# Tensor engine: how the input-projection and output-projection row units wait for their split activation operands (hT and mg)

A Trainium2 kernel in raw Bass, reviewed for correctness before it was run.

## The reference

~~~python
import jax, jax.numpy as jnp
from jax import lax
import numpy as np
D_MODEL = 1024
BATCH = 1
SEQ = 1024
DEPTH = 2
CHUNK = 64
HEAD_DIM = 64
A_HEADS = 8
A_LEFT_CHUNKS = 8
A_MAX_REL = 256
B_Q_HEADS = 8
B_KV_HEADS = 2
B_GROUP = B_Q_HEADS // B_KV_HEADS
B_WINDOW = 128
B_LEFT_CHUNKS = B_WINDOW // CHUNK - 1
ROPE_THETA = 10000.0
RMS_EPS = 1e-6
WIDTH_A = A_HEADS * HEAD_DIM
WIDTH_B = B_Q_HEADS * HEAD_DIM
KV_WIDTH_B = B_KV_HEADS * HEAD_DIM
SPLITS = (WIDTH_A, WIDTH_A, WIDTH_A, WIDTH_A, WIDTH_B, KV_WIDTH_B, KV_WIDTH_B, WIDTH_B, D_MODEL, D_MODEL)
D_IN = sum(SPLITS)
kernel_name = "hybrid_chunked_relbias_swa_sink_gated_merge"
def rmsnorm(x, g):
    xf = x.astype(jnp.float32)
    y = xf * lax.rsqrt(jnp.mean(xf * xf, axis=-1, keepdims=True) + RMS_EPS)
    return (y * g.astype(jnp.float32)).astype(x.dtype)
def rope(t, pos):
    half = t.shape[-1] // 2
    inv_freq = ROPE_THETA ** (-jnp.arange(half, dtype=jnp.float32) / half)
    ang = pos.astype(jnp.float32)[..., None] * inv_freq
    cos = jnp.cos(ang)[:, :, None, :]
    sin = jnp.sin(ang)[:, :, None, :]
    tf = t.astype(jnp.float32)
    t1, t2 = tf[..., :half], tf[..., half:]
    return jnp.concatenate([t1 * cos - t2 * sin, t2 * cos + t1 * sin], axis=-1).astype(t.dtype)
def chunk_band(t, left):
    b, s = t.shape[0], t.shape[1]
    n = s // CHUNK
    tc = t.reshape((b, n, CHUNK) + t.shape[2:])
    tp = jnp.pad(tc, [(0, 0), (left, 0)] + [(0, 0)] * (tc.ndim - 2))
    idx = jnp.arange(n)[:, None] + jnp.arange(left + 1)[None, :]
    band = tp[:, idx]
    return band.reshape((b, n, (left + 1) * CHUNK) + t.shape[2:])
def band_valid(n, left):
    ok = (jnp.arange(n)[:, None] - left + jnp.arange(left + 1)[None, :]) >= 0
    return jnp.repeat(ok, CHUNK, axis=1)
def chunked_relbias_attention(q, k, v, table):
    b, s, h, d = q.shape
    n = s // CHUNK
    band = (A_LEFT_CHUNKS + 1) * CHUNK
    qc = q.reshape(b, n, CHUNK, h, d)
    kb = chunk_band(k, A_LEFT_CHUNKS)
    vb = chunk_band(v, A_LEFT_CHUNKS)
    scores = jnp.einsum('bnqhd,bnkhd->bhnqk', qc, kb, preferred_element_type=jnp.float32) * (d ** -0.5)
    rel = A_LEFT_CHUNKS * CHUNK + jnp.arange(CHUNK)[:, None] - jnp.arange(band)[None, :]
    rel_idx = jnp.clip(rel, -A_MAX_REL, A_MAX_REL) + A_MAX_REL
    bias = table.astype(jnp.float32)[:, rel_idx]
    scores = scores + bias[None, :, None, :, :]
    valid = band_valid(n, A_LEFT_CHUNKS)
    scores = jnp.where(valid[None, None, :, None, :], scores, -jnp.inf)
    p = jax.nn.softmax(scores, axis=-1).astype(v.dtype)
    out = jnp.einsum('bhnqk,bnkhd->bnqhd', p, vb)
    return out.reshape(b, s, h * d)
def sliding_window_sink_gqa(q, k, v, sink):
    b, s, h, d = q.shape
    n = s // CHUNK
    band = (B_LEFT_CHUNKS + 1) * CHUNK
    qc = q.reshape(b, n, CHUNK, B_KV_HEADS, B_GROUP, d)
    kb = chunk_band(k, B_LEFT_CHUNKS)
    vb = chunk_band(v, B_LEFT_CHUNKS)
    scores = jnp.einsum('bnqhgd,bnshd->bhgnqs', qc, kb, preferred_element_type=jnp.float32) * (d ** -0.5)
    valid = band_valid(n, B_LEFT_CHUNKS)
    scores = jnp.where(valid[None, None, None, :, None, :], scores, -jnp.inf)
    sk = sink.astype(jnp.float32).reshape(B_KV_HEADS, B_GROUP)
    sk = jnp.broadcast_to(sk[None, :, :, None, None, None], scores.shape[:-1] + (1,))
    p = jax.nn.softmax(jnp.concatenate([scores, sk], axis=-1), axis=-1)[..., :band].astype(v.dtype)
    out = jnp.einsum('bhgnqs,bnshd->bnqhgd', p, vb)
    return out.reshape(b, s, h * d)
def setup_inputs(seed: int = 0) -> dict:
    key = jax.random.key(seed)
    ks = jax.random.split(key, 10)
    x = jax.random.normal(ks[0], (BATCH, SEQ, D_MODEL), jnp.float32)
    offsets = jax.random.randint(ks[1], (BATCH,), 0, 100000, dtype=jnp.int32)
    positions = offsets[:, None] + jnp.arange(SEQ, dtype=jnp.int32)[None, :]
    norm_g = 1.0 + 0.05 * jax.random.normal(ks[2], (DEPTH, D_MODEL), jnp.float32)
    w_in = jax.random.normal(ks[3], (DEPTH, D_MODEL, D_IN), jnp.float32) * D_MODEL ** -0.5
    rel_bias = 0.5 * jax.random.normal(ks[4], (DEPTH, A_HEADS, 2 * A_MAX_REL + 1), jnp.float32)
    sinks = 0.5 * jax.random.normal(ks[5], (DEPTH, B_Q_HEADS), jnp.float32)
    w_a_out = jax.random.normal(ks[6], (DEPTH, WIDTH_A, D_MODEL), jnp.float32) * WIDTH_A ** -0.5
    w_b_out = jax.random.normal(ks[7], (DEPTH, WIDTH_B, D_MODEL), jnp.float32) * WIDTH_B ** -0.5
    w_out = jax.random.normal(ks[8], (DEPTH, D_MODEL, D_MODEL), jnp.float32) * D_MODEL ** -0.5
    final_g = 1.0 + 0.05 * jax.random.normal(ks[9], (D_MODEL,), jnp.float32)
    return {"x": x, "positions": positions, "norm_g": norm_g, "w_in": w_in,
            "rel_bias": rel_bias, "sinks": sinks, "w_a_out": w_a_out,
            "w_b_out": w_b_out, "w_out": w_out, "final_g": final_g}
def reference(x, positions, norm_g, w_in, rel_bias, sinks, w_a_out, w_b_out, w_out, final_g):
    b, s, _ = x.shape
    split_idx = [int(i) for i in np.cumsum(SPLITS)[:-1]]
    for l in range(DEPTH):
        h = rmsnorm(x, norm_g[l])
        proj = jnp.einsum('bsd,de->bse', h, w_in[l])
        qa, ka, va, za, qb, kb, vb, zb, ga, gb = jnp.split(proj, split_idx, axis=-1)
        ya = chunked_relbias_attention(qa.reshape(b, s, A_HEADS, HEAD_DIM),
                                       ka.reshape(b, s, A_HEADS, HEAD_DIM),
                                       va.reshape(b, s, A_HEADS, HEAD_DIM), rel_bias[l])
        ya = jnp.einsum('bse,ed->bsd', ya * jax.nn.silu(za), w_a_out[l])
        qbr = rope(qb.reshape(b, s, B_Q_HEADS, HEAD_DIM), positions)
        kbr = rope(kb.reshape(b, s, B_KV_HEADS, HEAD_DIM), positions)
        yb = sliding_window_sink_gqa(qbr, kbr, vb.reshape(b, s, B_KV_HEADS, HEAD_DIM), sinks[l])
        yb = jnp.einsum('bse,ed->bsd', yb * jax.nn.silu(zb), w_b_out[l])
        merged = jax.nn.sigmoid(ga) * ya + jax.nn.sigmoid(gb) * yb
        x = x + jnp.einsum('bsd,de->bse', merged, w_out[l])
    return rmsnorm(x, final_g)
_drawn_inputs = setup_inputs
def setup_inputs(seed=0):
    import zlib
    import numpy as np
    out = dict(_drawn_inputs(seed))
    spreads = {}
    factors = {'norm_g': 6.359, 'sinks': 8.0}
    for name, (base, spread) in spreads.items():
        noise = np.random.default_rng([zlib.crc32(name.encode()), seed]).standard_normal(out[name].shape)
        drawn = base * np.exp(spread * noise) if base else spread * noise
        out[name] = __import__('jax').numpy.asarray(drawn.astype(out[name].dtype))
    for name, factor in factors.items():
        out[name] = (out[name] * factor).astype(out[name].dtype)
    return out
~~~

## The kernel before

This version passed the check below.

Parts that the change does not touch are left out, as marked.

~~~python
from contextlib import ExitStack
import concourse.bass as bass
import numpy as np
from concourse import mybir
from concourse.bass import ds
F32 = mybir.dt.float32
F32R = mybir.dt.float32r
I32 = mybir.dt.int32
ACT = mybir.ActivationFunctionType
ALU = mybir.AluOpType
P = 128
DEPTH = 2
SEQ = 1024
D = 1024
CHUNK = 64
HD = 64
HEADS = 8
A_LEFT = 4
B_LEFT = 1
A_MAX_REL = 256
WIDTH = HEADS * HD
KV_HEADS = 2
KVW = KV_HEADS * HD
D_IN = 4 * WIDTH + WIDTH + 2 * KVW + WIDTH + 2 * D
HALF = HD // 2
ROPE_THETA = 10000.0
EPS = 1e-6
SCALE = HD ** -0.5
BIG = 1e30
KC = D // P
ST = SEQ // P
HP = HEADS // 2
COL = dict(zip(("qA", "kA", "vA", "zA", "qB", "kB", "vB", "zB", "gA", "gB"),
               np.cumsum([0, WIDTH, WIDTH, WIDTH, WIDTH, WIDTH, KVW, KVW, WIDTH, D]).tolist()))
N_B = 6
N_V = 4
N_T = 8
N_Z = 8
N_M = 3 * KC
N_O = KC
W_B, W_V = 0, N_B
W_T = W_V + N_V
W_Z = W_T + N_T
W_M = W_Z + N_Z
W_O = W_M + N_M
NW = W_O + N_O
SLOTS = 4
RAW = 2
UB, UV, UT = 6, 4, 8
NU = UB + UV + UT
TILES = 2 * ST
SPLIT0, X_NEW0, O_DONE0, ZY0, SILU0, SIG0, MM0 = 2, 4, 1, 1, 2, 4, 6
TAB_STEPS = 17
PI2 = (6.25, 135 / 2 ** 12, 237 / 2 ** 20)
PI2 += (2 * np.pi - sum(PI2),)
STAGES = {
# ... lines 57 to 64 left out
def pipeline(eng, name, l, which, stages):
# ... lines 66 to 70 left out
    with eng.Fori(1, HP) as it:
        for s in range(TILES):
            for stage, lag in order:
                if s >= lag:
                    stages[stage](l, which, it, s - lag)
                else:
                    stages[stage](l, which, it - 1, s - lag + TILES)
    for s in range(TILES, TILES + max(lag for _, lag in order)):
# ... lines 79 to 81 left out
def build(nc, x, positions, norm_g, w_in, rel_bias, sinks, w_a_out, w_b_out, w_out, final_g,
          rope_freq, out):
    ctx = ExitStack()
    with ctx:
# ... lines 86 to 88 left out
        def sem(name):
            return ctx.enter_context(nc.semaphore(name))
        def scratch(name, shape, dt):
            return nc.dram_tensor(name, shape, dt, kind="Internal").ap()
        hT_hi = at("hT_hi", [P, KC, SEQ], F32R, 0)
        hT_lo = at("hT_lo", [P, KC, SEQ], F32R, 32)
        mg_hi = at("mg_hi", [P, KC, SEQ], F32R, 0)
        mg_lo = at("mg_lo", [P, KC, SEQ], F32R, 32)
        xt = at("xt", [P, ST, D], F32, 64)
        xs = at("xs", [P, ST, D], F32, 96)
# ... lines 99 to 104 left out
        PT = {"A": 2, "B": 4}
# ... lines 106 to 109 left out
        SW = (A_LEFT + 1) * P
# ... lines 111 to 150 left out
        TW = 2 * A_MAX_REL + 1
        table = at("table", [DEPTH * HEADS, TW], F32, 177)
        EXT = SW + P - 1
        ext = at("ext", [DEPTH * HEADS, EXT], F32, 180)
        g_row = at("g_row", [P, D], F32, 168)
        acc = ctx.enter_context(nc.psum_tensor("acc", [P, 8, 512], F32))
# ... lines 157 to 194 left out
        ht_hi = sem("ht_hi")
        ht_lo = sem("ht_lo")
        u_done = sem("u_done")
        rope_m = sem("rope_m")
        rope_o = sem("rope_o")
# ... lines 200 to 231 left out
        mg_h = sem("mg_h")
        mg_l = sem("mg_l")
        o_done = sem("o_done")
        x_new = sem("x_new")
        gain_in = sem("gain_in")
        fin_y = sem("fin_y")
        out_s = sem("out_s")
        PAIRS = TILES // 2
        ORDER = {"A": 0, "B": 1}
        LEFT = {"A": A_LEFT, "B": B_LEFT}
        WIDE = {"A": SW, "B": 2 * P}
        SB = {"A": 8, "B": 8}
        TR_BANKS = {"A": (4, 5), "B": (2, 3, 4, 5)}
        AV_BANKS = {"A": (6, 7), "B": (6, 7)}
# ... lines 246 to 256 left out
        def v_total(l, which, it):
            before = l * 16 * (HP + KV_HEADS)
            return before + 16 * (it + 1 if which == "A" else HP + it // 2 + 1)
        def stored_after(l, s, more=0):
            n = [8] * (UB - 2) + [6] * 2 + [8] * UV + [2] * UT
# ... lines 262 to 270 left out
        def groups(which, t):
            n = first_group(which, t)
            nb = blocks(which, t % ST)[1]
            parts = [(0, nb)] if nb <= 4 else [(0, nb - nb // 2), (nb - nb // 2, nb // 2)]
            banks = TR_BANKS[which]
            return [(n + i, banks[(n + i) % len(banks)], a, k) for i, (a, k) in enumerate(parts)]
        def first_group(which, t):
            return sum(1 if blocks(which, j % ST)[1] <= 4 else 2 for j in range(t))
        GROUPS = {w: first_group(w, TILES) for w in "AB"}
        assert all(GROUPS[w] % len(TR_BANKS[w]) == 0 for w in "AB")
        def group_no(l, which, it, g):
            before = l * HP * (GROUPS["A"] + GROUPS["B"])
            return before + (it * GROUPS["A"] + g if which == "A" else HP * GROUPS["A"] + it * GROUPS["B"] + g)
        def slots_of(which, t, a, k):
            m = t % ST
            s0 = blocks(which, m)[0] - (2 * (m // 2) - LEFT[which]) + a
            return (slice(None), (t // 2) % PT[which], slice(s0, s0 + k), slice(m % 2 * P, m % 2 * P + P))
        def mm_no(l, i, step):
            return l * 6 * KC + 6 * i + ("A0", "A1", "B0", "S0", "B1", "S1").index(step) + 1 + MM0
# ... lines 290 to 293 left out
        def av_rows(which, t, part):
            banks = AV_BANKS[which]
            return acc[part * HD:part * HD + HD, banks[(t // 2) % len(banks)], 0:256]
        def qk_dst(which, t):
            return flat(t % 2) if which == "A" else acc[:, t % 2, :]
        def is_first(it):
            return isinstance(it, int) and it == 0
        def used(l, n):
            if n < W_T:
                return u_done, l * NU + 2 * (n // 2) + 2
            if n < W_Z:
                return u_done, l * NU + UB + UV + (n - W_T) + 1
            if n < W_M:
                return z_done, l * N_Z + (n - W_Z) + 1
            if n < W_O:
                i, d = divmod(n - W_M, 3)
                return (yo_done, l * 4 * KC + 4 * i + 4) if d == 2 else (g_done, l * 4 * KC + 4 * i + 2 * d + 2)
            return o_done, l * KC + 2 * ((n - W_O) // 2) + 2 + O_DONE0
        held = {e: sem(f"held_{e}") for e in ("sp", "pool", "pe", "dve")}
        def hold(name, eng, s, value):
# ... lines 314 to 317 left out
        def _(sp):
# ... lines 319 to 324 left out
            NH = KC // 2
# ... lines 326 to 335 left out
            def head_qk(l, which, it, u):
                s = unit_in[u]
                if which == "A":
                    one = qkA[ds(2 * it + u, 1)].rearrange("a b h p s -> (a b) h p s")
                    q, k = one[0], one[1]
                else:
                    q, k = qB[2 * it + u], kB[it // 2]
                sp.dma_start(q_st[u][:, :].bitcast(F32), q).then_inc(s, 16)
# ... lines 344 to 353 left out
            def head_v(l, which, it, u):
                if which == "A":
                    v = vA[ds(2 * it + u, 1)].rearrange("a p m h c -> (a p) m h c")
                elif it % 2:
                    return
                else:
                    v = vB[it // 2]
                sp.dma_start(v_st[u][:, :, :, :].bitcast(F32), v).then_inc(v_in[u], 16)
# ... lines 362 to 375 left out
            with sp.Fori(0, DEPTH) as l:
# ... lines 377 to 418 left out
                for n in range(2):
                    load(l, W_O + n, (W_O + n) % RAW, full(w_o_v, l, P * n))
                sp.wait_ge(yo_done, 4 * KC * (l + 1))
                for m in range(ST):
                    sp.dma_start(xt[:, m, :], xd_v[:, m, :]).then_inc(x_back, 16)
                for n in range(2, N_O):
                    load(l, W_O + n, (W_O + n) % RAW, full(w_o_v, l, P * n))
            sp.wait_ge(mg_l, DEPTH * 2 * KC)
            sp.dma_start(g_row[:, :], final_g.rearrange("(a c) -> a c", a=1).to_broadcast([P, D])
                         ).then_inc(gain_in, 16)
# ... lines 429 to 434 left out
        def _(pool):
            for s, v in ((split, SPLIT0), (x_new, X_NEW0), (o_done, O_DONE0), (zy_done, ZY0),
                         (silu_done, SILU0), (sig_done, SIG0), (mm_done, MM0)):
                pool.sem_inc(s, v)
# ... lines 439 to 443 left out
            def split_block(l, n):
                raw, hi, lo = w_raw[:, n % RAW], w_hi[:, n % SLOTS], w_lo[:, n % SLOTS]
                pool.wait_ge(raw_in[n % RAW], 32 * (l * (NW // 2) + n // 2 + 1))
                if n < 2:
                    pool.wait_ge(o_done, l * KC + O_DONE0)
                elif n >= SLOTS:
                    pool.wait_ge(*used(l, n - SLOTS))
# ... lines 451 to 468 left out
                last.then_inc(filled, 1)
                hold("pool", pool, filled, l * FILLS + n + 1)
            early, late, every = slice(0, CHUNK), slice(CHUNK, P), slice(0, P)
            first, last = slice(0, CHUNK), slice(SW - CHUNK, SW)
            fills_a = [(rows, cols, b, -BIG) for b in bias["A"] for rows, cols in ((late, first), (early, last))]
            c4 = [slice(j * CHUNK, j * CHUNK + CHUNK) for j in range(4)]
            fills_b = [(every, c4[0], bias["B"][0], -BIG), (every, c4[2], bias["B"][0], 0.0),
                       (early, c4[1], bias["B"][0], 0.0), (late, c4[1], bias["B"][0], -BIG),
                       (early, c4[3], bias["B"][0], -BIG), (late, c4[3], bias["B"][0], 0.0)]
            FILLS = len(fills_a) + len(fills_b) + 2
            with pool.Fori(0, DEPTH) as l:
                for n in range(W_T + 2):
                    split_block(l, n)
                hold("pool", pool, st_lo, l * NU + UB)
                zeros(l, 0, "A")
                for n, f in enumerate(fills_a):
                    fill(l, 1 + n, *f)
                pool.sem_inc(mask_set, 1)
                pool.sem_inc(zero_set, 1)
                for n in range(W_T + 2, W_Z + 2):
                    split_block(l, n)
                pipeline(pool, "pool", l, "A", {"pr": probs})
                hold("pool", pool, tr_done, group_no(l, "B", 0, 0))
                for n, f in enumerate(fills_b):
                    fill(l, 1 + len(fills_a) + n, *f)
                pool.sem_inc(mask_set, 1)
                hold("pool", pool, av_done, pair_no(l, "B", 0, 0))
                zeros(l, 1 + len(fills_a) + len(fills_b), "B")
                pool.sem_inc(zero_set, 1)
                pipeline(pool, "pool", l, "B", {"pr": probs})
                for n in range(W_Z + 2, NW):
                    split_block(l, n)
        @block.tensor
        def _(pe):
            def mm3(dst, stat, mov, first, last):
                pe.matmul(dst, stat[0], mov[0], start=first, stop=False)
                pe.matmul(dst, stat[0], mov[1], start=False, stop=False)
                return pe.matmul(dst, stat[1], mov[0], start=False, stop=last)
            def t_half(c, chunks, mov, at_chunk, banks, h):
                cols = slice(h * 512, h * 512 + 512)
                for i, k in enumerate(chunks):
                    mm = mm3(pair(banks)[:, h, :], [w[:, c % SLOTS, k, :] for w in (w_hi, w_lo)],
                             [t[:, at_chunk + i, cols] for t in mov], i == 0, i == len(chunks) - 1)
                return mm
            def t_unit(*unit):
                t_half(*unit, 0)
                return t_half(*unit, 1)
            def rows_unit(c, stat, half, banks, between=None):
                two = slice(c % SLOTS, c % SLOTS + 2)
                for j in range(4):
                    if between:
                        between(j)
                    rows = slice((4 * half + j) * P, (4 * half + j) * P + P)
                    for k in range(KC):
                        mm = mm3(flat(banks)[:, 256 * j:256 * j + 256], [t[:, k, rows] for t in stat],
                                 [w[:, two, k, :] for w in (w_hi, w_lo)], k == 0, k == KC - 1)
                return mm
            hT = (hT_hi, hT_lo)
            def rotated(l, u):
                pe.wait_ge(rope_o, l * 2 * UB + 2 * u + 2)
                if u >= 2:
                    pe.wait_ge(st_lo, l * NU + u - 1)
                for cb in range(2 if u < UB - 2 else 1):
                    for j in range(4):
                        mm = pe.transpose(pair(2 + u % 2)[:, cb, j * P:j * P + P],
                                          rot[:, u % 2, j, cb * P:cb * P + P], ident[:, :])
                mm.then_inc(rt_ps, 1)
            def qk(l, which, it, t):
                u, m = divmod(t, ST)
                lo, nb = blocks(which, m)
                if m == 0:
                    pe.wait_ge(unit_in[u], unit_total(l, which, it))
                if not (is_first(it) and t < 2):
                    pe.wait_ge(mx_done, tile_no(l, which, it, t) - 1)
                w = max(nb, 2) * P
                for i, (a, b) in enumerate([(0, w)] if w <= 512 else [(0, w // 2), (w // 2, w)]):
                    dst = pair(t % 2)[:, i, 0:b - a] if which == "A" else acc[:, t % 2, 0:b - a]
                    keys = slice(lo * P + a, lo * P + b)
                    q = q_st[u][:, m * P:m * P + P]
                    pe.matmul(dst, q, k_st[u][:, keys], start=True, stop=False)
                    mm = pe.matmul(dst, q, k_sw[u][:, keys], start=False, stop=True)
                mm.then_inc(qk_done, 1)
            def tr(l, which, it, t):
                buf, cols, nb = scores(which, t)
                if which == "A" and is_first(it) and t == 0:
                    pe.wait_ge(st_lo, (l + 1) * NU)
                if which == "B" and is_first(it) and t == 0:
                    pe.wait_ge(pl_done, group_no(l, "B", 0, 0))
                pe.wait_ge(pr_done, tile_no(l, which, it, t) + 1)
                for g, bank, first, k in groups(which, t):
                    if not (is_first(it) and g < len(TR_BANKS[which])):
                        pe.wait_ge(pl_done, group_no(l, which, it, g) - len(TR_BANKS[which]) + 1)
                    for i in range(k):
                        a = cols.start + (first + i) * P
                        mm = pe.transpose(acc[:, bank, i * P:i * P + P], buf[:, a:a + P], ident[:, :])
                    mm.then_inc(tr_done, 1)
            def av(l, which, it, t, half):
                if t % 2 == 0:
                    return
                u, m = divmod(t, ST)
                a = m // 2
                no = pair_no(l, which, it, t // 2)
                banks = AV_BANKS[which]
                if half == 0:
                    if m == 1:
                        pe.wait_ge(v_in[u], v_total(l, which, it))
                    if which == "B" and is_first(it) and t == 1:
                        pe.wait_ge(y_done, pair_no(l, "B", 0, 0))
                    pe.wait_ge(pl_done, group_no(l, which, it, first_group(which, t + 1)))
                    if not (is_first(it) and t // 2 < len(banks)):
                        pe.wait_ge(y_done, no - len(banks) + 1)
                dst = acc[:, banks[(t // 2) % len(banks)], 0:256]
                slots = list(range(max(0, LEFT[which] - 2 * a), LEFT[which] + 2))
                cut = (len(slots) + 1) // 2
                for i in (slots[cut:] if half else slots[:cut]):
                    j = 2 * a - LEFT[which] + i
                    p_hi_lo = [t_[:, (t // 2) % PT[which], i, :] for t_ in (pt_hi[which], pt_lo[which])]
                    if which == "B":
                        mm = mm3(dst[0:HD], [v_st[u][:, j, part, :] for part in range(2)], p_hi_lo,
                                 i == slots[0], i == slots[-1])
                        continue
                    v = v_st[u][:, j, :, :].rearrange("p h c -> p (h c)")
                    pe.matmul(dst, v, p_hi_lo[0], start=i == slots[0], stop=False)
                    mm = pe.matmul(dst, v, p_hi_lo[1], start=False, stop=i == slots[-1])
                if half == 1:
                    mm.then_inc(av_done, 1)
            def transposes(h, k, bank):
                for j in range(4):
                    mm = pe.transpose(acc[:, bank, j * P:j * P + P],
                                      xs[:, 4 * h + j, k * P:k * P + P], ident[:, :])
                mm.then_inc(ht_ps, 1)
            pe.wait_ge(ident_s, 2)
            with pe.Fori(0, DEPTH) as l:
                pe.wait_ge(xs_done, l * ST + 4)
                for k in range(KC):
                    pe.wait_ge(x_new, l * KC + k // 2 - 3 + X_NEW0)
                    transposes(0, k, k)
                pe.wait_ge(ht_lo, l * 2 * KC + KC)
                def second_half(j):
                    if j < 2:
                        return
                    pe.wait_ge(xs_done, (l + 1) * ST)
                    for k in range(4 * j - 8, 4 * j - 4):
                        if k >= 4:
                            pe.wait_ge(ht_lo, l * 2 * KC + KC + k - 3)
                        transposes(1, k, 4 + k % 4)
                for u in range(UB + UV):
                    if u % 2 == 0:
                        pe.wait_ge(split, l * NW + u + 2 + SPLIT0)
                    if u == 1:
                        pe.wait_ge(ht_lo, (l + 1) * 2 * KC)
                    if u >= 2 and u < UB:
                        pe.wait_ge(rope_m, l * 2 * UB + 2 * (u - 2) + 2)
                    if UB <= u < UB + 2:
                        pe.wait_ge(rope_m, l * 2 * UB + 2 * (u - 2) + 2)
                        pe.wait_ge(vb_lo, l * 2 + u - UB + 1)
                    if u >= UB + 2:
                        pe.wait_ge(st_lo, l * NU + u - 1)
                    rows_unit(u - u % 2, hT, u % 2, u % 2, second_half if u == 0 else None).then_inc(u_done, 1)
                    if 1 <= u <= UB:
                        rotated(l, u - 1)
                with pe.Fori(0, N_T // 4) as ib:
                    for j in range(4):
                        pe.wait_ge(split, l * NW + W_T + 4 * ib + j + 1 + SPLIT0)
                        pe.wait_ge(st_lo, l * NU + UB + UV + 4 * ib + j - 1)
                        t_unit(W_T + j, range(KC), hT, 0, 2 + j % 2).then_inc(u_done, 1)
                for which in "AB":
                    if which == "B":
                        hold("pe", pe, mx_done, tile_no(l, "B", 0, 0))
                    pipeline(pe, "pe", l, which, {"qk": qk, "tr": tr, "av0": lambda *n: av(*n, 0),
                                                        "av1": lambda *n: av(*n, 1)})
                hold("pe", pe, mx_done, tile_no(l + 1, "A", 0, 0))
                with pe.Fori(0, N_Z // 4) as ib:
                    for j in range(4):
                        b = 4 * ib + j
                        pe.wait_ge(split, l * NW + W_Z + b + 1 + SPLIT0)
                        pe.wait_ge(silu_done, l * N_Z + b - 1 + SILU0)
                        if j == 1:
                            pe.wait_ge(pl_done, group_no(l + 1, "A", 0, 0))
                        t_unit(W_Z + j, range(KC), hT, 0, j % 2).then_inc(z_done, 1)
                hold("pe", pe, silu_done, (l + 1) * N_Z - 1 + SILU0)
                with pe.Fori(0, KC // 4) as ib:
                    for j in range(4):
                        i = 4 * ib + j
                        c = W_M + 3 * j
                        for br in range(2):
                            pe.wait_ge(split, l * NW + W_M + 3 * i + br + 1 + SPLIT0)
                            for h in range(2):
                                pe.wait_ge(sig_done, l * 4 * KC + 4 * (i - 1) + 2 * br + h + 1 + SIG0)
                                t_half(c + br, range(KC), hT, 0, 2 * br, h).then_inc(g_done, 1)
                        pe.wait_ge(split, l * NW + W_M + 3 * i + 3 + SPLIT0)
                        pe.wait_ge(yg_l, (l + 1) * N_Z)
                        for br in range(2):
                            for h in range(2):
                                pe.wait_ge(mm_done, mm_no(l, i - 1, "AB"[br] + str(h)))
                                t_half(c + 2, range(4 * br, 4 * br + 4), (yg_hi, yg_lo), 4 * br,
                                       2 * br + 1, h).then_inc(yo_done, 1)
                for f in range(N_O):
                    if f < 2:
                        pe.wait_ge(mg_l, l * 2 * KC + (f + 1) * KC)
                    if f % 2 == 0:
                        pe.wait_ge(split, l * NW + W_O + f + 2 + SPLIT0)
                    if f >= 4:
                        pe.wait_ge(x_new, l * KC + f - 3 + X_NEW0)
                    rows_unit(W_O + f - f % 2, (mg_hi, mg_lo), f % 2, f % 4).then_inc(o_done, 1)
        @block.scalar
        def _(act):
            copy = ACT.Copy
            for s, dst, src in ((rope_in, pos_i[:, :], positions.rearrange("b (m p) -> p (b m)", p=P)),
                                (rope_in, freq[:, :], rope_freq.rearrange("(a c) -> a c", a=1).to_broadcast([P, HALF])),
                                (table_in, table[:, :], rel_bias.rearrange("l h r -> (l h) r")),
                                (const_in, g_t, norm_g.rearrange("l (k p) -> p (l k)", p=P)),
                                (const_in, nsink, sinks.rearrange("l h -> (l h)").rearrange("(a c) -> a c", a=1)
                                 .to_broadcast([P, DEPTH * HEADS]))):
                with nc.allow_non_contiguous_dma(reason="a few KB"):
                    act.dma_start(dst, src).then_inc(s, 16)
            def exps(l, which, it, t):
                buf, cols, _ = scores(which, t)
                i = t % SB[which]
                end = cols.stop + (1 if which == "B" else 0)
                act.wait_ge(mx_done, tile_no(l, which, it, t) + 1)
                act.activation(buf[:, cols.start:end], buf[:, cols.start:end], ACT.Exp,
                               bias=nmax[:, i:i + 1], scale=-1.0,
                               accum_out=esum[:, i:i + 1]).then_inc(ex_done, 1)
            def p_hi(l, which, it, t):
                if is_first(it) and t == 0:
                    act.wait_ge(zero_set, 2 * l + 1 + ORDER[which])
                if t % 2 == 0 and not (is_first(it) and t // 2 < PT[which]):
                    act.wait_ge(av_done, pair_no(l, which, it, t // 2) - PT[which] + 1)
                for g, bank, first, k in groups(which, t):
                    act.wait_ge(tr_done, group_no(l, which, it, g) + 1)
                    act.activation(pt_hi[which][slots_of(which, t, first, k)],
                                   acc[:, bank, 0:k * P].rearrange("p (n c) -> p n c", c=P),
                                   copy).then_inc(ph_done, 1)
            def y_out(l, which, it, t):
                if t % 2 == 0:
                    return
                u, m = divmod(t, ST)
                a = m // 2
                if which == "A" and is_first(it) and t == 1:
                    for s in (NU - 2, NU - 1):
                        act.wait_ge(stored[s % 2], stored_after(l, s))
                act.wait_ge(av_done, pair_no(l, which, it, t // 2) + 1)
                if which == "A":
                    act.activation(y_rows(which, it, t), av_rows(which, t, 1 - u), copy).then_inc(y_half, 1)
                else:
                    act.activation(y_rows(which, it, t), av_rows(which, t, 0), copy).then_inc(y_done, 1)
            def stage(l, u, c, ib=0):
                act.wait_ge(st_lo, l * NU + u + 1)
                if UB - 2 <= c < UB:
                    act.wait_ge(vb_lo, l * 2 + c - UB + 3)
                half, s = c % 2, stored[c % 2]
                rows, tiles = slice(512 * half, 512 * half + 512), slice(4 * half, 4 * half + 4)
                for i, st in enumerate((stage_hi, stage_lo)):
                    src = st[:, c % 2, :].bitcast(F32)
# ... lines 724 to 734 left out
                    elif c < UB + UV:
                        for j in range(4):
                            act.dma_start(vA[4 * ((c - UB) // 2) + j, :, tiles, i, :], by_row[:, :, j, :]
                                          ).then_inc(s, 16)
                    else:
                        t = c - UB - UV
                        act.dma_start(qkA[ds(4 * ib + t // 2 * 2, 2), t % 2, i], src).then_inc(s, 16)
# ... lines 742 to 751 left out
            for m in range(ST):
                act.wait_ge(x_in[m], 16)
                squares(m, 0, D if m < 4 else 768, 0)
                if m == 3:
                    root(0, 0)
# ... lines 757 to 760 left out
            with act.Fori(0, DEPTH) as l:
                act.wait_ge(g_set, l + 1)
                for i in range(2 * KC):
# ... lines 764 to 768 left out
                    act.wait_ge(ht_ps, l * 2 * KC + i + 1)
                    act.activation(hT_hi[:, k, h * 512:h * 512 + 512], acc[:, 4 + k % 4 if h else k, :], copy,
                                   scale=g_now[:, k:k + 1]).then_inc(ht_hi, 1)
                for u in range(UB + UV):
# ... lines 773 to 777 left out
                    elif u < UB:
# ... lines 779 to 783 left out
                        act.activation(stage_hi[:, u % 2, 0:512], pair(2 + u % 2)[:, 0, :], copy).then_inc(st_hi, 1)
                    else:
                        act.wait_ge(u_done, l * NU + u + 1)
                        act.activation(stage_hi[:, u % 2, :], flat(u % 2), copy).then_inc(st_hi, 1)
                    stage(l, u, u)
                act.activation(warm[:, 1:2], warm[:, 0:1], ACT.Exp)
                with act.Fori(0, N_T // 4) as ib:
                    for j in range(4):
                        c = UB + UV + j
                        act.wait_ge(stored[j % 2], stored_after(l, c - 2, 2 * ib))
                        act.wait_ge(u_done, l * NU + c + 4 * ib + 1)
                        act.activation(stage_hi[:, j % 2, :], flat(2 + j % 2), copy).then_inc(st_hi, 1)
                        stage(l, c + 4 * ib, c, ib)
# ... lines 797 to 809 left out
                def sigmoid(i, br, h):
                    cols = slice(512 * h, 512 * h + 512)
                    act.wait_ge(g_done, l * 4 * KC + 4 * i + 2 * br + h + 1)
                    act.wait_ge(mm_done, mm_no(l, i, f"A{h}") if br else mm_no(l, i - 1, f"S{h}"))
                    act.activation(sg[:, cols], pair(2 * br)[:, h, :], ACT.Sigmoid).then_inc(sig_done, 1)
                def merged_hi(i, h):
                    cols = slice(512 * h, 512 * h + 512)
                    act.wait_ge(mm_done, mm_no(l, i, f"S{h}"))
                    act.activation(mg_hi[:, i, cols], merged[:, i, cols], copy).then_inc(mg_h, 1)
                with act.Fori(0, KC - 1) as i:
                    for br in range(2):
# ... lines 821 to 844 left out
        def _(dve):
# ... lines 846 to 854 left out
            step(dve.tensor_tensor(a0.rearrange("p (m c) -> p m c", m=ST),
                                   pos_f[:, :].unsqueeze(2).to_broadcast([P, ST, HALF]),
                                   freq[:, :].unsqueeze(1).to_broadcast([P, ST, HALF]), ALU.mult))
            step(dve.tensor_scalar(tn, a0, 1 / (2 * np.pi), None, ALU.mult))
            step(dve.tensor_copy(tn_i, tn))
            step(dve.tensor_copy(tn, tn_i))
            for part in PI2:
                step(dve.scalar_tensor_tensor(out=a0, in0=tn, scalar=-part, in1=a0, op0=ALU.mult, op1=ALU.add))
            for a, op, lim in ((a0, ALU.is_gt, np.pi), (a0, ALU.is_lt, -np.pi), (a1, ALU.is_gt, np.pi)):
                if a is a1:
                    step(dve.tensor_scalar(a1, a0, np.pi / 2, None, ALU.add))
                step(dve.tensor_scalar(wr, a, lim, -2 * lim, op, ALU.mult))
                step(dve.tensor_tensor(a, a, wr, ALU.add))
# ... lines 868 to 871 left out
            dve.tensor_scalar(ext[:, 0:far], table[:, TW - 1:TW].to_broadcast([DEPTH * HEADS, far]),
                              1 / SCALE, None, ALU.mult).then_inc(ext_ready, 1)
            dve.tensor_scalar(ext[:, far:EXT], table[:, TW - 1:TW - 1 - (EXT - far):-1], 1 / SCALE, None,
                              ALU.mult).then_inc(ext_ready, 1)
            dve.wait_ge(const_in, 32)
            step(dve.tensor_scalar(nsink, nsink, -1.0, None, ALU.mult))
            def buffer_free(l, which, it, t):
                if not (is_first(it) and t < SB[which]):
                    before = first_group(which, (t - SB[which]) % TILES + 1) - (GROUPS[which] if t < SB[which] else 0)
                    dve.wait_ge(tr_done, group_no(l, which, it, before))
            def sinks_of(l, which, it, t):
# ... lines 883 to 888 left out
            def maxes(l, which, it, t):
# ... lines 890 to 893 left out
                if which == "A":
                    buffer_free(l, which, it, t)
                    start = 3e38
                else:
                    dve.wait_ge(sk_done, (l * HP + it) * TILES + t + 1)
                    start = buf[:, cols.stop:cols.stop + 1]
# ... lines 900 to 922 left out
            def rope(l, u):
                h = u % 2
                wide = 8 if u < UB - 2 else 4
                ps = flat(h).rearrange("p (m g c) -> p m g c", m=4, c=HALF)[:, :, 0:wide, :]
                dve.wait_ge(u_done, l * NU + u + 1)
                for dst, tb in ((r_cos, cos_t), (r_sin, sin_t)):
                    dve.tensor_tensor(dst[:, :, :].rearrange("p m (g c) -> p m g c", c=HALF)[:, :, 0:wide, :], ps,
# ... lines 930 to 939 left out
            def lo_of(l, u, c):
# ... lines 941 to 945 left out
                elif c < UB:
                    dve.tensor_tensor(lo[:, 0:512], pair(2 + s)[:, 0, :], hi[:, 0:512],
                                      ALU.subtract).then_inc(st_lo, 1)
                else:
                    dve.tensor_tensor(lo, flat(s if c < UB + UV else 2 + s), hi, ALU.subtract).then_inc(st_lo, 1)
            def v_lo_of(l, u):
                s = u % 2
# ... lines 953 to 957 left out
            def inverse_root(n, h):
                squares = 4 if isinstance(n, int) and n == h == 0 else 8 + 32 * n + 4 * h
                four = slice(4 * h, 4 * h + 4)
                ms, y, t = ssq[:, four], rstd[:, four], rsq[:, four]
# ... lines 962 to 966 left out
                for i, ins in enumerate((
                        lambda: dve.reciprocal(y, rms[:, four]),
                        lambda: dve.tensor_tensor(t, y, y, ALU.mult),
                        lambda: dve.tensor_tensor(t, t, ms, ALU.mult),
                        lambda: dve.tensor_scalar(t, t, -0.5, 1.5, ALU.mult, ALU.add),
                        lambda: dve.tensor_tensor(y, y, t, ALU.mult))):
                    ins().then_inc(rs_done, 1)
                    dve.wait_ge(rs_done, 5 * (2 * n + h) + i + 1)
            def over_rms(m):
                dve.tensor_scalar(xs[:, m, :], xt[:, m, :], rstd[:, m:m + 1], None, ALU.mult).then_inc(xs_done, 1)
            inverse_root(0, 0)
            for m in range(4):
                over_rms(m)
            dve.wait_ge(tab_act, 2)
            with dve.Fori(0, DEPTH) as l:
                dve.tensor_copy(g_now, g_t.rearrange("p (l k) -> p l k", l=DEPTH)[:, ds(l, 1), :]
                                .rearrange("p a k -> p (a k)")).then_inc(g_set, 1)
                for i in range(2 * KC):
# ... lines 985 to 990 left out
                    dve.wait_ge(ht_hi, l * 2 * KC + i + 1)
                    dve.scalar_tensor_tensor(out=hT_lo[:, k, cols], in0=acc[:, 4 + k % 4 if h else k, :],
                                             scalar=g_now[:, k:k + 1], in1=hT_hi[:, k, cols].bitcast(F32),
                                             op0=ALU.mult, op1=ALU.subtract).then_inc(ht_lo, 1)
                for u in range(UB):
                    rope(l, u)
# ... lines 997 to 1019 left out
                def product(i, br, h):
# ... lines 1021 to 1023 left out
                    dve.wait_ge(yo_done, l * 4 * KC + 4 * i + 2 * br + h + 1)
                    dve.tensor_tensor(sg[:, cols] if br else mg, pair(2 * br + 1)[:, h, :], sg[:, cols],
                                      ALU.mult).then_inc(mm_done, 1)
                    if br:
                        dve.wait_ge(mm_done, mm_no(l, i, f"B{h}"))
                        dve.tensor_tensor(mg, mg, sg[:, cols], ALU.add).then_inc(mm_done, 1)
                def merged_lo(i, h):
                    cols = slice(512 * h, 512 * h + 512)
                    dve.wait_ge(mg_h, l * 2 * KC + h * KC + i + 1)
                    dve.tensor_tensor(mg_lo[:, i, cols], merged[:, i, cols], mg_hi[:, i, cols].bitcast(F32),
                                      ALU.subtract).then_inc(mg_l, 1)
                with dve.Fori(0, KC - 1) as i:
                    for br in range(2):
# ... lines 1037 to 1049 left out
                for f in range(N_O):
                    c0, h = 256 * (f // 2), f % 2
                    dve.wait_ge(o_done, l * KC + f + 1 + O_DONE0)
                    xv = xt[:, 4 * h:4 * h + 4, c0:c0 + 256]
                    dve.tensor_tensor(xv, flat(f % 4).rearrange("p (m c) -> p m c", m=4), xv,
# ... lines 1055 to 1060 left out
            for m in range(ST):
                if m == 4:
                    inverse_root(DEPTH, 1)
                if m < 4:
                    dve.wait_ge(xs_done, DEPTH * ST + m + 1)
                    dve.tensor_tensor(xs[:, m, :], xs[:, m, :], g_row[:, :], ALU.mult).then_inc(fin_y, 1)
                else:
                    dve.scalar_tensor_tensor(out=xs[:, m, :], in0=xt[:, m, :], scalar=rstd[:, m:m + 1],
                                             in1=g_row[:, :], op0=ALU.mult, op1=ALU.mult).then_inc(fin_y, 1)
_INS = ["x", "positions", "norm_g", "w_in", "rel_bias", "sinks", "w_a_out", "w_b_out", "w_out", "final_g"]
def kernel(**inputs):
# ... lines 1072 to 1077 left out
    for name, a in values:
        arrays[f"in_{name}"] = a
        args.append(nc.dram_tensor(f"in_{name}", a.shape, mybir.dt.from_np(a.dtype), kind="ExternalInput").ap())
    out = nc.dram_tensor("out_0", (1, SEQ, D), F32, kind="ExternalOutput").ap()
# ... lines 1082 to 1085 left out
~~~

## The change

The first two row units of the input projection and of the output projection used to wait for a whole half of the normalised or merged activations, all eight 128-row chunks, before their first matmul. The change gives `rows_unit` a `ready(k)` callback, called in the first row block just before chunk k is used, so each matmul triple waits only for the chunk it reads. The tensor engine can then start accumulating while the scalar and vector engines still produce the later chunks. The later row blocks need no waits, because the first block has already waited for all eight chunks.

~~~diff
--- before.py
+++ after.py
@@ -512,15 +512,17 @@
                 return mm
             def t_unit(*unit):
                 t_half(*unit, 0)
                 return t_half(*unit, 1)
-            def rows_unit(c, stat, half, banks, between=None):
+            def rows_unit(c, stat, half, banks, ready=None, between=None):
                 two = slice(c % SLOTS, c % SLOTS + 2)
                 for j in range(4):
                     if between:
                         between(j)
                     rows = slice((4 * half + j) * P, (4 * half + j) * P + P)
                     for k in range(KC):
+                        if ready and j == 0:
+                            ready(k)
                         mm = mm3(flat(banks)[:, 256 * j:256 * j + 256], [t[:, k, rows] for t in stat],
                                  [w[:, two, k, :] for w in (w_hi, w_lo)], k == 0, k == KC - 1)
                 return mm
             hT = (hT_hi, hT_lo)
@@ -602,9 +604,8 @@
                 pe.wait_ge(xs_done, l * ST + 4)
                 for k in range(KC):
                     pe.wait_ge(x_new, l * KC + k // 2 - 3 + X_NEW0)
                     transposes(0, k, k)
-                pe.wait_ge(ht_lo, l * 2 * KC + KC)
                 def second_half(j):
                     if j < 2:
                         return
                     pe.wait_ge(xs_done, (l + 1) * ST)
@@ -614,18 +615,18 @@
                         transposes(1, k, 4 + k % 4)
                 for u in range(UB + UV):
                     if u % 2 == 0:
                         pe.wait_ge(split, l * NW + u + 2 + SPLIT0)
-                    if u == 1:
-                        pe.wait_ge(ht_lo, (l + 1) * 2 * KC)
                     if u >= 2 and u < UB:
                         pe.wait_ge(rope_m, l * 2 * UB + 2 * (u - 2) + 2)
                     if UB <= u < UB + 2:
                         pe.wait_ge(rope_m, l * 2 * UB + 2 * (u - 2) + 2)
                         pe.wait_ge(vb_lo, l * 2 + u - UB + 1)
                     if u >= UB + 2:
                         pe.wait_ge(st_lo, l * NU + u - 1)
-                    rows_unit(u - u % 2, hT, u % 2, u % 2, second_half if u == 0 else None).then_inc(u_done, 1)
+                    rows_unit(u - u % 2, hT, u % 2, u % 2,
+                              (lambda k: pe.wait_ge(ht_lo, l * 2 * KC + u * KC + k + 1)) if u < 2 else None,
+                              second_half if u == 0 else None).then_inc(u_done, 1)
                     if 1 <= u <= UB:
                         rotated(l, u - 1)
                 with pe.Fori(0, N_T // 4) as ib:
                     for j in range(4):
@@ -663,15 +664,15 @@
                                 pe.wait_ge(mm_done, mm_no(l, i - 1, "AB"[br] + str(h)))
                                 t_half(c + 2, range(4 * br, 4 * br + 4), (yg_hi, yg_lo), 4 * br,
                                        2 * br + 1, h).then_inc(yo_done, 1)
                 for f in range(N_O):
-                    if f < 2:
-                        pe.wait_ge(mg_l, l * 2 * KC + (f + 1) * KC)
                     if f % 2 == 0:
                         pe.wait_ge(split, l * NW + W_O + f + 2 + SPLIT0)
                     if f >= 4:
                         pe.wait_ge(x_new, l * KC + f - 3 + X_NEW0)
-                    rows_unit(W_O + f - f % 2, (mg_hi, mg_lo), f % 2, f % 4).then_inc(o_done, 1)
+                    rows_unit(W_O + f - f % 2, (mg_hi, mg_lo), f % 2, f % 4,
+                              (lambda k: pe.wait_ge(mg_l, l * 2 * KC + f * KC + k + 1)) if f < 2 else None
+                              ).then_inc(o_done, 1)
         @block.scalar
         def _(act):
             copy = ACT.Copy
             for s, dst, src in ((rope_in, pos_i[:, :], positions.rearrange("b (m p) -> p (b m)", p=P)),
~~~

## The check

The check is the build for the chip, then a run in the instruction-level simulator with its race detector on. The run must end, and the outputs must be finite and agree with the reference within bounds. The ways it can end:

A. it passes
B. a data race: two accesses to the same memory (SBUF, PSUM or DRAM) that nothing orders, a PSUM bank conflict among them
C. a semaphore race: a wait that different increments can meet, or an increment or clear that is not ordered with a wait and can change what the wait sees
D. deadlock or hang: instructions wait on each other for ever, whether the build finds the cycle, the simulator stops, or the run times out
E. NaN or inf turns up in an output or on the way
F. wrong values: finite, but they differ from the reference by more than the check allows
G. a read of memory that was never written or still holds another tile's data, or an access out of bounds
H. the build refuses the kernel: no space, an operand or instruction that the hardware rules do not allow, or a check of the builder such as low-precision accumulation
I. the chip stops the program with an error

## The review, before the run

**Order of `ht_lo`.** PE now waits for `l * 2 * KC + u * KC + k + 1`. DVE increments `ht_lo` once per `i`, sixteen per layer. PE issues `transposes(0, k, k)` in k order, and ACT waits `ht_ps >= l * 2 * KC + i + 1`. Count k+1 is therefore chunk k of half 0. For half 1, the untouched wait `ht_lo, l * 2 * KC + KC + k - 3` frees the bank of chunk k-4, so count 8+k+1 is chunk k. For l=1, u=1, k=7 the wait is 16+8+8 = 32, the layer's last increment.

**Data behind one count.** DVE waits `ht_hi >= l * 2 * KC + i + 1` before it writes `hT_lo`. Waiting on `ht_lo` alone therefore also orders PE after ACT's `hT_hi` write. Writes still in flight go to other chunks, so they share no bytes with `t[:, k, rows]`.

**PSUM, u = 0.** This is the main new overlap.
- Block j=0 writes `flat(0)[:, 0:256]`, which is bank 0. It starts at `ht_lo >= 16l+1`, when ACT and DVE have both read bank 0 for i=0. They then read banks 1 to 7 only.
- Block j=1 stays in bank 0. Bank 1 is first written at j=2, after `ht_lo >= 16l+8`.
- `second_half(2)` writes banks 4–7, also after that point. `second_half(3)` keeps its own waits.
- No other `start=True` matmul enters bank 0 while the j=0 group is open.

**PSUM, u = 1.** It writes banks 2 and 3, whose half-0 readers have finished, while ACT and DVE read banks 4–7. `rotated(l, 0)` writes banks 4 and 5 only after u=1 has waited for all 16 counts.

**Order of `mg_l`.** This place deserves the least trust, because the call sites of `merged_hi` and `merged_lo` are not shown. `merged_lo` waits `mg_h, l * 2 * KC + h * KC + i + 1`, which makes sense only if ACT works half by half with i ascending. The old wait of 8 for f=0 required half 0 to come first on DVE. A natural DVE loop gives count h·8+i+1, exactly the new wait. A permuted i order on DVE would break it, but nothing suggests one.

**PSUM, f = 0 and 1.**
- For f=0, the early write goes to bank 0, last read by `sigmoid(7, 0, 0)`. `mg_hi` lies over `hT_hi`, so `merged_hi(0, 0)` must come after the last gate matmuls on half 0. In ACT's order that is after this sigmoid. Bank 1 is written only after eight counts.
- For f=1, the early write goes to bank 2, read by product A0 of i=7. f=0 has already seen count 8, which needs S0 of i=7, and A0 precedes S0.
- f=2 and f=3 come after all sixteen counts, as before.

**Deadlock.** Waits only move later in PE's order. Counts 1–8 of `ht_lo` need half-0 transposes, already issued. Counts 9–16 need half-1 transposes, issued inside u=0 and before u=1. `mg_l` needs gate and yo matmuls issued before f=0. The split wait now precedes the activation wait, but Pool does not depend on these new matmuls.

**Signals downstream.** `u_done` for u=0 and u=1 still implies 8 and 16 counts, and `o_done` for f=0 and f=1 likewise, so consumers keep their guarantees.

**Semaphore races.** In the code shown, DVE alone increments `ht_lo` and `mg_l`, in program order, with no clear. Every threshold has one meaning.

**Python.** The lambdas run within the same trip, so `u`, `f` and `l` are current. Both callers of `rows_unit` match the new argument order, and `ready` fires only at j=0 for `u < 2` or `f < 2`.

**Numerics and shapes.** Matmul operands, order and start/stop flags are unchanged. No new buffer or uninitialised read appears.

Chances: A 91%, B 4%, C 1%, D 1%, E 0.5%, F 1%, G 0.5%, H 0.7%, I 0.3%.

Forecast: A.

## The result

The version passed the check.

## Which parts matter

Each of these was run through the same check:

- the change without its part at lines 606 to 606 (from `pe.wait_ge(ht_lo, l * 2 * KC + KC)`) of the kernel before: passed the check
- the change without its part at lines 627 to 627 (from `rows_unit(u - u % 2, hT, u % 2, u % 2, second_half if u == 0 else None`) of the kernel before: was refused by the build ("IndexError: slice (Some(1024), Some(1152), None) for dimension 2 is out of range [0, 1024] for [128, 8, 1024] /   line 626, in _: rows_unit(u - u % 2, hT, u % 2, u % 2, second_half if u == 0 else None).then_inc(u_done, 1) /   line 524, in rows_unit: ready(k)")
- the change without its part at lines 667 to 673 (from `if f < 2:`) of the kernel before: passed the check

## Why

**The split hidden layer, `hT`.** PE now waits `l * 2 * KC + u * KC + k + 1` on `ht_lo`. With KC = 8, unit 0 waits for 16l+1 to 16l+8 and unit 1 for 16l+9 to 16l+16. DVE raises `ht_lo` once per `i`, sixteen times a layer, and half 0 is transposed in k order by `transposes(0, k, k)`. Count 16l+k+1 therefore means chunk k of half 0. One count covers both operands, because DVE first passes `dve.wait_ge(ht_hi, l * 2 * KC + i + 1)`. A threshold one lower would let PE read a chunk of `hT_lo` still being written (not run).

**Bank 0 during unit 0.** The first half's transposes fill banks 0 to 7, one per chunk. The unit's j=0 block starts a group in bank 0 at count 16l+1. ACT and DVE have then both finished with bank 0 and go on to banks 1 to 7. Block j=1 stays in bank 0 and j=2 is the first in bank 1. `second_half(2)` enters banks 4 to 7, again at j=2. Block j=0 ends only after 16l+8, when every half-0 read is over. The `j == 0` guard relies on that block walking all eight chunks before the later blocks start, and on each count covering all 512 columns of a chunk's half.

**Unit 1 and what follows it.** It writes banks 2 and 3 while the half-1 readers use banks 4 to 7. `rotated(l, 0)` then writes banks 4 and 5, after unit 1 has waited for 16l+16. That last wait replaces the removed `pe.wait_ge(ht_lo, (l + 1) * 2 * KC)`.

**The merged operand, `mg`.** The thresholds reach 16 + 8 + 8 = 32 for l=1, f=1, k=7. This agrees with `sp.wait_ge(mg_l, DEPTH * 2 * KC)`. `merged_lo` waits `l * 2 * KC + h * KC + i + 1` on `mg_h`, which fits half by half, i ascending.

The early write of f=0 lands in bank 0, which ACT last read in the gate sigmoid of the last chunk. The printed wait inside `merged_hi(0, 0)` names only chunk 0's own sum, `mm_no(l, i, f"S{h}")`. The order against that sigmoid can come from ACT's program order. It should hold, since `mg_hi` has the same address as `hT_hi` and may be written only after the last gate matmuls on half 0. For f=1, f=0 has already seen count 8. That implies the last chunk's S0, and A0, the last reader of bank 2, comes before S0.

**No cycle.** Counts 1 to 8 of `ht_lo` need transposes that PE issued earlier. Counts 9 to 16 need those issued inside unit 0. The `mg_l` counts need gate and `yo` matmuls issued before f=0.

**The runs with a part left out.** Keeping the wide half-0 wait passed, and so did keeping the old `mg_l` waits. Both only add ordering, so they show that each of these two parts can be left out by itself, not how tight the new thresholds are.

The second run listed decides a different matter. With the old call line, `second_half` fell into the fifth positional slot, now `ready`. At k=4 it asked for chunk 8, columns 1024 to 1152, and the build refused. Signature and call had to change together.

**What stays open.** No run tried a lower threshold. The order of the `merged_hi` and `merged_lo` calls is inferred from their waits and supported by the pass, not read off a printed line. No run shown measures time.

## On a chip

The simulator pass does not show that PE writing bank 0 or 2 while ACT and DVE work in other banks is clean on silicon. The Trainium skill's page "PSUM — Partial Sum Buffer" reports that pairs of engines on different banks ran clean, while the same bank and quadrant raises `PSUM_COLLISION`. Whether the earlier start saves any time on a chip rests on nothing shown.

## The review in hindsight

The review was right. The deciding step was following the banks as well as the data: block j=0 starts in bank 0 "when ACT and DVE have both read bank 0 for i=0", and bank 1 and banks 4–7 are entered only after count 16l+8. The old half-wide wait had protected all of these at once, so each needed its own check.

It also checked that "Both callers of `rows_unit` match the new argument order". The run with the old call line shows that this mattered, since a mismatch there is refused by the build.

One step is firmer than its support: "In ACT's order that is after this sigmoid." The printed wait in `merged_hi` gives only chunk 0's sum, so this order is inferred from `mg_hi` sharing memory with `hT_hi`. The review did mark the `mg_l` order as the least trusted place.

## What to carry to other kernels

When one wide wait is split into a wait per chunk, list everything the wide wait ordered, PSUM banks about to be overwritten included, and find for each the narrow wait that now covers it. Check that the nth increment of the semaphore means the nth chunk the consumer reads, and that the first block waits for every chunk before later blocks go without waits. When a helper gains a positional parameter ahead of an existing one, check every call: here the old call line passed one callback in the other's place and the build refused it.
